# A change to a kernel

A Trainium2 kernel in raw Bass. Each change is traced through the code before it is run; then its result is given, and at the end why.

## The inputs

From the reference program:

~~~python
D_MODEL = 2048
BATCH = 1
SEQ = 256
DEPTH = 1
N_MIXERS = 3
EPS = 1e-6
SB_HEADS = 16
SB_HEAD_DIM = D_MODEL // SB_HEADS
SB_WIDTH = SB_HEADS * SB_HEAD_DIM
Q_BLOCK = 128
GM_CHUNK = 128
GM_GROUPS = 16
GM_WIDTH = D_MODEL
GM_GROUP_DIM = GM_WIDTH // GM_GROUPS
SSD_INNER = 2 * D_MODEL
SSD_HEAD_DIM = 64
SSD_HEADS = SSD_INNER // SSD_HEAD_DIM
SSD_GROUPS = 8
SSD_HPG = SSD_HEADS // SSD_GROUPS
SSD_STATE = 128
SSD_CONV = 4
SSD_CHUNK = 128
SSD_CONV_DIM = SSD_INNER + 2 * SSD_GROUPS * SSD_STATE
SSD_PROJ = SSD_INNER + SSD_CONV_DIM + SSD_HEADS
MLP_HIDDEN = 4 * D_MODEL
N_A = len(range(0, DEPTH, N_MIXERS))
N_B = len(range(1, DEPTH, N_MIXERS))
N_C = len(range(2, DEPTH, N_MIXERS))
DEPTH_2 = 2
MIX = D_MODEL
D_MLA = MIX // 2
D_CONV = MIX - D_MLA
N_HEADS = 8
NOPE_DIM = 128
ROPE_DIM = 64
V_DIM = D_MLA // N_HEADS
QK_DIM = NOPE_DIM + ROPE_DIM
Q_LORA = 512
KV_LORA = 256
ROPE_THETA = 10000.0
CONV_K = 31
_drawn_inputs = setup_inputs
def setup_inputs(seed=0):
    out = dict(first_inputs(seed))
    for name, value in second_inputs(seed + 1).items():
        if name != "x":
            out[name + "_2"] = value
    return out
def setup_inputs(seed=0):
    import zlib
    import numpy as np
    out = dict(_drawn_inputs(seed))
    spreads = {}
    factors = {'norm_mix_g': 3.837,
     'norm_mlp_g': 3.291,
     'sb_q_norm_g': 8.0,
     'sb_k_norm_g': 8.0,
     'ada_b_2': 4.893,
     'norm_g_2': 3.779,
     'q_lat_g_2': 8.0,
     'kv_lat_g_2': 8.0,
     'q_norm_g_2': 8.0,
     'k_norm_g_2': 8.0,
     'glu_b_2': 8.0,
     'dw_b_2': 8.0,
     'conv_ln_g_2': 5.456,
     'conv_ln_b_2': 8.0,
     'b_pw_2': 8.0}
    for name, (base, spread) in spreads.items():
        noise = np.random.default_rng([zlib.crc32(name.encode()), seed]).standard_normal(out[name].shape)
        drawn = base * np.exp(spread * noise) if base else spread * noise
        out[name] = __import__('jax').numpy.asarray(drawn.astype(out[name].dtype))
    for name, factor in factors.items():
        out[name] = (out[name] * factor).astype(out[name].dtype)
    return out
~~~

## The kernel

This version passes the check below. Parts that the changes do not touch are left out, as marked.

~~~python
import numpy as np
import concourse.bass as bass
from concourse import mybir
from collections import defaultdict
from contextlib import ExitStack
F32 = mybir.dt.float32
F32R = mybir.dt.float32r
I32 = mybir.dt.int32
ALU = mybir.AluOpType
ACT = mybir.ActivationFunctionType
AXX = mybir.AxisListType.X
K = 1024
EPS = 1e-6
D = 2048
NR, NH, LA = 5, 4, 3
# ... lines 16 to 18 left out
    def up(self, *name):
        self.n += self.step
        self.value[name] = self.n
        return self.sem, self.step
    def at(self, *name):
        return self.sem, self.value.get(name, 1)
class Banks:
    def __init__(self, P, first, ready, emptied):
        self.P, self.first, self.sem_ready, self.sem_emptied = P, first, ready, emptied
# ... lines 28 to 32 left out
    def ap(self, name):
        return self.P[:, self.first + self.use.get(name, 0) % 4, :]
    def filled(self, name):
        return self.sem_ready[self.use.get(name, 0) % 4], 1
    def ready(self, name):
        n = self.use.get(name, 0)
        return self.sem_ready[n % 4], n // 4 + 1
    def drained(self, name):
        return self.sem_emptied[self.use.get(name, 0) % 4], 1
    def emptied(self, name):
        n = self.use.get(name, 0)
        return self.sem_emptied[n % 4], n // 4 + 1
class Nothing:
    def wait_ge(self, *a, **k):
        return self
# ... lines 48 to 51 left out
        self.g, self.c, self.src, self.r0, self.k0, self.nk, self.c0, self.w = g, c, src, r0, k0, nk, c0, w
        self.first, self.last, self.pair, self.n = first, last, pair, n
        self.halves = g[0] == "z" and c < 4
def build(nc, A, out):
    ctx = ExitStack()
    with ctx:
        sem = lambda n: ctx.enter_context(nc.semaphore(n))
        at = [16640]
        def put(name, shape, dt=F32, off=None, align=32):
            size = int(np.prod(shape[1:])) * 4
            if off is None:
                off = at[0] = (at[0] + align - 1) // align * align
                at[0] += size
            return nc.alloc_sbuf_tensor_at(name, shape, dt, offset=off)
        RAW = put("RAW", [128, NR, 1024])
        WH = put("WH", [128, NH, 1024], F32R)
        WL = put("WL", [128, NH, 1024], F32R)
        X = put("X", [128, 2, D])
# ... lines 70 to 75 stand in the diff
        BL = put("BL", [128, 16, 256], F32R)
        oFB = at[0]
        FB = put("FB", [128, 4, 512])
        ACH = put("ACH", [128, 1024], F32R, off=oFB + 4 * K)
        oPB = at[0]
# ... lines 81 to 87 left out
        MOD = put("MOD", [128, 2, 48])
# ... lines 89 to 97 left out
        SCL = put("SCL", [128, 16], off=oCC)
        ST = put("ST", [128, 80])
        GQ = put("GQ", [128, 4])
        oS = (at[0] + 255) // 256 * 256
# ... lines 102 to 113 left out
        SQ = put("SQ", [128, 1024], off=oS + 8 * K)
        V1 = put("V1", [128, 2, 512], off=oS + 12 * K)
        QT1 = put("QT1", [128, 2, 4, 256], off=oS + 16 * K)
        TL = put("TL", [128, 4, 384], off=oS + 24 * K)
        TA = put("TA", [128, 4, 384], off=oS + 30 * K)
        TN = put("TN", [128, 4, 384], off=oS + 36 * K)
        TNH = put("TNH", [128, 4, 384], F32R, off=oS + 24 * K)
        TNL = put("TNL", [128, 4, 384], F32R, off=oS + 36 * K)
# ... lines 122 to 128 stand in the diff
        AG = put("AG", [128, 8, 64], off=oS + 35 * K)
        UT = put("UT", [128, 8, 286], off=oS)
        SQL = put("SQL", [128, 4, 512], off=oS)
        SMG = put("SMG", [128, 2, 1024], off=o2)
        SCG = put("SCG", [128, 2, 1024], off=o2 + 8 * K)
# ... lines 134 to 157 left out
        P = ctx.enter_context(nc.psum_tensor("P", [128, 8, 512], F32))
# ... lines 159 to 161 left out
        rows = [[("norm_mlp_g", 16), ("norm_g_2", 32), ("q_lat_g_2", 8), ("kv_lat_g_2", 4),
# ... lines 163 to 179 left out
        units, done, after, pairs_used, side = [], {}, defaultdict(list), [0, 0], [0]
        opened = {}
        def unit(g, c, src, r0, k0, nk, c0, w, first, last, pair=None):
            if first:
                p = side[0] if pair is None else pair
                side[0] = 1 - p
                opened[g, c] = (p, pairs_used[p])
                pairs_used[p] += 1
            done[g, c] = len(units)
            units.append(Unit(g, c, src, r0, k0, nk, c0, w, first, last, opened[g, c][0], opened[g, c][1]))
# ... lines 190 to 205 left out
        for cs in ((0, 1), (2, 3)):
            for lo, hi in ((0, 12), (12, 16)):
                for c in cs:
                    for k in range(lo, hi, 2):
                        unit("wo", c, A["sb_w_o"][0], k * 128, k, 2, 512 * c, 512, k == 0, k == 14)
        for c in range(4):
            d = done["wo", c]
            after[d] += [("x_add", "wo", c), ("x_square", "wo", c)]
            after[d + 2].append(("x_turn", "m1", 2 * c))
# ... lines 215 to 227 stand in the diff
                    unit(("m2", e), c, A["mlp_w_out"][0], e * 1024 + k * 128, k, 2, 512 * c, 512, k == 0, k == 6)
                if e < 7 or c < 3:
                    after[done[("m2", e), c]].append(("x_add", ("m2", e), c))
                if e == 7 and c < 3:
                    after[done[("m2", e), c]].append(("x_square", ("m2", e), c))
# ... lines 233 to 379 left out
        pair_emptied = [sem("pair_emptied0"), sem("pair_emptied1")]
        T = Banks(P, 4, [sem(f"bank_ready{i}") for i in range(4)], [sem(f"bank_emptied{i}") for i in range(4)])
        half_done, half_of = sem("half_done"), {("m2", 7): 1, ("ob", 0): 2, ("ob", 1): 3}
# ... lines 383 to 388 left out
        tally = lambda n: Tally(sem(n))
        first_h, first_l = tally("first_high"), tally("first_low")
        one_r, ada_h, ada_l, ada_row = tally("ones_rounded"), tally("ada_high"), tally("ada_low"), tally("ada_row")
        un_r, tn_high, tn_low = tally("sum_masks_rounded"), tally("sb_neg_high"), tally("sb_neg_low")
        cols, c_act, angle_d, angle_a = tally("columns"), tally("c_act"), tally("angle_vec"), tally("angle_sin")
        sq_sum, ms, rstd = tally("square_sums"), tally("mean_square"), tally("rstd")
# ... lines 395 to 401 stand in the diff
        q_sq, q_ms, q_rstd, q_rot, rot = tally("q_squares"), tally("q_mean"), tally("q_rstd"), tally("q_rotated"), tally("rotating")
        k_sq, k_ms, k_rs, k_nrm, k_rope = tally("k_squares"), tally("k_mean"), tally("k_rstd"), tally("k_scale"), tally("k_rope")
        rope_zero = tally("rope_rows_cleared")
        mx, ex, rcp, o_high = tally("score_max"), tally("score_exp"), tally("score_recip"), tally("o_high")
        conv_d, x_mid, p_bias, p_gated = tally("conv"), tally("x_half_added"), tally("p_biased"), tally("p_gated")
# ... lines 407 to 413 stand in the diff
            p, n = opened[g, c]
            return pair_emptied[p], n + 1
        def psum(g, c, t, w=512):
            return P[:, 2 * opened[g, c][0] + t, 0:w]
        flat = lambda ap: ap.rearrange("p a b -> p (a b)")
        tiles = lambda ap: ap.rearrange("p (a b) -> p a b", b=128)
        low_of = {"qkv": (AH, AL), "wo": (BH, BL), "m1": (AH, AL)}
# ... lines 421 to 431 left out
        def tensor_program(e):
            def bank(name):
                n = T.take(name)
                if n >= 4:
                    e.wait_ge(T.sem_emptied[n % 4], n // 4)
                return T.ap(name)
            def turn(pb, src, i, kt, last=None):
                for t in range(2):
                    m = e.transpose(pb[:, (2 * i + t) * 128:(2 * i + t + 1) * 128], src[:, t, kt * 128:(kt + 1) * 128], IDN)
                return m
            def x_turn(g, i):
                pb = bank(("x_turn", g, i))
                e.wait_ge(*((s_x1, 16) if (g, i) == ("qkv", 1) else x_ready[g, i // 2]))
                turn(pb, X, 0, 2 * i)
                turn(pb, X, 1, 2 * i + 1).then_inc(*T.filled(("x_turn", g, i)))
            def x_first(k):
                pb = bank(("x_first", k))
                e.wait_ge(s_x[0], 16)
                turn(pb, X, 0, k).then_inc(*T.filled(("x_first", k)))
# ... lines 451 to 466 left out
            def ada_sum(l, pc):
# ... lines 468 to 471 left out
                for i in range(2):
                    pb = bank(("ada", l, pc, i))
                    e.matmul(pb, ONR[:, :], ACH[:, i * 512:(i + 1) * 512], start=True, stop=False)
                    e.matmul(pb, ONR[:, :], ACL[:, slot, i * 512:(i + 1) * 512], start=False, stop=True).then_inc(*T.filled(("ada", l, pc, i)))
            def mod_turn(l):
                pb = bank(("mod", l))
                e.wait_ge(s_mods, 16 * (l + 1))
                e.transpose(pb[:, 0:48], MR[0:48, :], CST[0:48, 0:48]).then_inc(*T.filled(("mod", l)))
            def qk_turn(j, kind):
                e.wait_ge(*qk_done.at(j, kind))
                for hp in range(2):
# ... lines 483 to 485 left out
                    m.then_inc(*T.filled(("qk", j, kind, hp)))
            def sb_scores(j, hp):
                for kind in range(2):
                    e.wait_ge(*T.emptied(("qk", j, kind, hp)))
                for h in (2 * hp, 2 * hp + 1):
# ... lines 491 to 493 left out
                    m.then_inc(*T.filled(("z", j, h)))
            def sb_sums(j, hp):
# ... lines 496 to 502 left out
                for h, pb in zip(heads, pbs):
                    e.matmul(pb[:, 128:256], NGR[:, :], TNH[:, h, 256:384], start=False, stop=False, skip_group_check=True)
                    m = e.matmul(pb[:, 128:256], NGR[:, :], TNL[:, h, 256:384], start=False, stop=True, skip_group_check=True)
                    m.then_inc(*T.filled(("sum", j, h)))
            def sb_out(j, hp):
                pb = bank(("av", j, hp))
                e.wait_ge(*emptied("qkv", 3 * j + 2))
                for i in range(2):
                    h = 2 * hp + i
                    e.wait_ge(*a_mask.at(j, h))
                    o = pb[:, i * 256:(i + 1) * 256]
                    v0, v1 = V1[:, 0, h * 128:(h + 1) * 128], V1[:, 1, h * 128:(h + 1) * 128]
                    e.matmul(o[:, 0:128], v0, TA[:, h, 0:128], start=True, stop=True)
# ... lines 516 to 526 stand in the diff
                for k in range(4):
                    m = e.matmul(pb[:, k * 128:(k + 1) * 128], X[:, t, (4 * q + k) * 128:(4 * q + k + 1) * 128], DG[:, t, :], start=True, stop=True)
                m.then_inc(*T.filled(("h", l, t, q)))
            def glu(l, ct):
                pb = bank(("glu", l, ct))
                U = (U0, U1)[ct // 2 % 2]
                e.wait_ge(*emptied(("z", l), ct // 2))
                turn(pb, U, 0, ct % 2)
                turn(pb, U, 1, 2 + ct % 2).then_inc(*T.filled(("glu", l, ct)))
            def lat_turn(l, c, i):
# ... lines 537 to 540 left out
                turn(pb, src, 1, 2 * i + 1).then_inc(*T.filled(("lat", l, c, i)))
            def att_turn(l, g, which):
# ... lines 543 to 553 left out
                m.then_inc(*T.filled(("tt", l, g, which)))
            def att_scores(l, g, h):
# ... lines 556 to 563 left out
                m.then_inc(*T.filled(("sc", l, g, h)))
# ... lines 565 to 570 left out
            def att_out(l, g):
# ... lines 572 to 579 left out
                m.then_inc(*T.filled(("ao", l, g)))
            def att_back(l, g):
# ... lines 582 to 585 left out
                turn(pb, src, 1, 1).then_inc(*T.filled(("ab", l, g)))
            def ln_mean(l):
                pb = bank(("lnm", l))
                for part in range(2):
                    e.wait_ge(*ln_d.at(l, "sum", part))
                for i, x in enumerate((FB[:, 2, 0:256], FB[:, 3, 0:256], FB[:, 3, 256:512])):
                    m = e.matmul(pb[:, 0:256], ONE, x, start=i == 0, stop=i == 2)
                m.then_inc(*T.filled(("lnm", l)))
            def ln_var(l):
# ... lines 595 to 600 left out
                m.then_inc(*T.filled(("lnv", l)))
            def ln_scale(l):
# ... lines 603 to 606 left out
                m.then_inc(*T.filled(("lnr", l)))
            def gate_row(l):
                pb = bank(("gate", l))
                e.wait_ge(*T.emptied(("mod", l)))
                e.transpose(pb[0:16, 0:128], MOD[:, l, 32:48], IDN).then_inc(*T.filled(("gate", l)))
            def p_turn(l, c, i):
                pb = bank(("pt2", l, c, i))
                e.wait_ge(*p_gated.at(l, c))
# ... lines 615 to 632 stand in the diff
                    e.wait_ge(*T.emptied(("lat", g[1], 4 if g[0] == "q" else 5, k // 2)))
                elif g[0] == "p":
                    e.wait_ge(*ul_low.at(g[1], k // 2))
                elif g[0] == "oa":
                    e.wait_ge(*T.emptied(("ab", g[1], k // 2)))
# ... lines 638 to 647 left out
            e.transpose(pb[:, 0:16], VR[0:16, 0, :], CST[0:16, 0:16]).then_inc(*T.filled(("mix", 0)))
# ... lines 649 to 653 left out
            def enter(n):
                u = units[n]
                if u.first and u.n:
                    e.wait_ge(pair_emptied[u.pair], u.n)
                if u.c == 0:
                    await_rows(u.g, u.k0)
                if n:
                    e.wait_ge(w_low, n + 1)
            def rows(n, k, t):
                u, s = units[n], n % NH
                H, L = low_of[u.g]
                if u.g[0] == "z" and u.c == 0:
                    l, kt = u.g[1], u.k0 + k
                    e.wait_ge(*h_low.at(l, t, kt // 4, kt // 2 % 2 if kt < 4 else 0))
                if n == 0 and t == 0:
                    e.wait_ge(*T.emptied(("x_first", k)))
                    e.wait_ge(*((w_low, 1) if k else first_l.at(0)))
                wh, wl = WH[:, s, k * u.w:(k + 1) * u.w], WL[:, s, k * u.w:(k + 1) * u.w]
                o = P[:, 2 * u.pair + t, 0:u.w]
                xh, xl = H[:, u.k0 + k, t * 128:(t + 1) * 128], L[:, u.k0 + k, t * 128:(t + 1) * 128]
# ... lines 674 to 679 stand in the diff
                        tasks[name](*a)
            def two_by_row(n):
                layer = L0.index(n) if n in L0 else None
                enter(n)
                for k in range(2):
                    rows(n, k, 0)
                if layer is not None:
                    h_turn(layer, 1, 0)
# ... lines 688 to 692 left out
                else:
                    h_turn(layer, 1, 1)
                for i in range(2):
                    rows(n + i, 0, 1)
                    rows(n + i, 1, 1).then_inc(unit_done, 1)
                    side_tasks(n + i)
            for n, u in enumerate(units):
                if n in by_row:
# ... lines 701 to 709 stand in the diff
            def wait_chunk(g, c):
                e.wait_ge(unit_done, done[g, c] + 1)
            scratch_free = []
            def square_sum(scratch, x, total, tally, *name, scale=1.0):
                if scratch_free:
                    e.wait_ge(*scratch_free.pop())
                e.activation(scratch, x, ACT.Square, scale=scale, accum_out=total).then_inc(*tally.up(*name))
                scratch_free.append(tally.at(*name))
            def x_turn(g, i):
                gain = VC[:, 0:16] if g == "qkv" else col["norm_mlp_g"]
                e.wait_ge(*(T.emptied(("mix", 0)) if g == "qkv" else cols.at("rest")))
                if g == "m1":
                    e.wait_ge(unit_done, done["qkv", 11] + 1)
                e.wait_ge(*T.ready(("x_turn", g, i)))
# ... lines 724 to 727 left out
            def x_first(k):
# ... lines 729 to 732 left out
                e.activation(AH[:, k, :], pb[:, 0:256], ACT.Copy, scale=VC[:, k:k + 1]).then_inc(*x_high.up("first", k))
            def w_first(k):
                e.wait_ge(*((raw_second, 16) if k else (raw[0], landed[0])))
                h = slice(512 * k, 512 * k + 512)
                e.activation(WH[:, 0, h], RAW[:, 0, h], ACT.Copy).then_inc(*((w_high, 1) if k else first_h.up(0)))
# ... lines 738 to 748 left out
            def x_end_square(g, t):
# ... lines 750 to 762 left out
            def qk_evict(j, kind):
# ... lines 764 to 770 left out
                m.then_inc(pair_emptied[opened["qkv", 3 * j + kind][0]], 1)
            def v_evict(j):
                wait_chunk("qkv", 3 * j + 2)
# ... lines 774 to 777 left out
                m.then_inc(pair_emptied[opened["qkv", 3 * j + 2][0]], 1)
            def qk_turn(j, kind):
                e.wait_ge(*cols.at("gq"))
                sc = GQ[:, 0:1] if kind == 0 else col["sb_k_norm_g"]
                for hp in range(2):
# ... lines 783 to 786 left out
                    e.activation(flat(QT1[:, kind, 2 * hp:2 * hp + 2, :]), T.ap(name), ACT.Copy, scale=sc).then_inc(*T.drained(name))
            def sb_scores(j, hp):
                for h in (2 * hp, 2 * hp + 1):
# ... lines 790 to 792 left out
                    e.activation(TL[:, h, :], T.ap(("z", j, h))[:, 0:384], ACT.Abs).then_inc(*lnexp.up(j, h, "abs"))
                    e.wait_ge(*lnexp.at(j, h, "abs"))
                    e.activation(TL[:, h, :], TL[:, h, :], ACT.Exp, scale=-1.0).then_inc(*lnexp.up(j, h, "exp"))
                    e.wait_ge(*lnexp.at(j, h, "exp"))
                    e.activation(TL[:, h, :], TL[:, h, :], ACT.Ln, bias=1.0).then_inc(*lnexp.up(j, h, "ln"))
            def sb_high(j, hp):
                if j == 0 and hp == 0:
                    e.wait_ge(s_cst, 16)
                    e.activation(UNR[:, :], UN, ACT.Copy)
                    e.activation(NGR[:, :], NG, ACT.Copy).then_inc(*un_r.up(0))
                for h in (2 * hp, 2 * hp + 1):
                    e.wait_ge(*tn_mask.at(j, h))
                    e.activation(TNH[:, h, :], TN[:, h, :], ACT.Copy).then_inc(*tn_high.up(j, h))
            def sb_sums(j, hp):
                for h in (2 * hp, 2 * hp + 1):
                    e.wait_ge(*T.emptied(("sum", j, h)))
                    e.activation(TA[:, h, :], TA[:, h, :], ACT.Exp).then_inc(*a_exp.up(j, h))
            def sb_out(j, hp):
                e.wait_ge(*T.ready(("av", j, hp)))
# ... lines 812 to 835 stand in the diff
            def h_first(l, t, i):
                e.wait_ge(*(T.emptied(("h", l, t, 0)) if i else h_full.at(l, t)))
                h_high_half(l, t, 2 * i, 2, (l, t, 0, i))
            def h_shift(l, t, q):
                name = ("h", l, t, q)
# ... lines 841 to 843 left out
                for j in range(4):
                    kt = 4 * q + j
                    m = e.activation(FB[:, buffer(t, q), j * 128:(j + 1) * 128], T.ap(name)[:, j * 128:(j + 1) * 128], ACT.Identity,
                                     scale=SCL[:, kt:kt + 1], bias=MOD[:, l, kt:kt + 1])
                m.then_inc(*T.drained(name))
            def h_split(l, t, q):
                e.wait_ge(*T.emptied(("h", l, t, q)))
                h_high_half(l, t, 4 * q, 4, (l, t, q, 0))
            def z_evict(l, c):
                g = ("z", l)
                wait_chunk(g, c)
                drained = (pair_emptied[opened[g, c][0]], 1)
                if c < 4:
                    dst = (U0, U1)[c % 2]
                    if c > 1:
                        e.wait_ge(*T.ready(("glu", l, 2 * c - 3)))
                    e.activation(dst[:, 0, :], psum(g, c, 0), ACT.Copy)
                    e.activation(dst[:, 1, :], psum(g, c, 1), ACT.Copy).then_inc(*drained)
                elif c == 4:
                    e.activation(NQ[:, 0, :], psum(g, c, 0), ACT.Copy)
                    e.activation(NQ[:, 1, :], psum(g, c, 1), ACT.Copy).then_inc(*drained)
# ... lines 865 to 867 left out
                elif c == 5:
# ... lines 869 to 871 left out
                    m.then_inc(*drained)
# ... lines 873 to 882 left out
            def glu(l, ct):
# ... lines 884 to 889 left out
            def lat_turn(l, c, i):
# ... lines 891 to 907 left out
            def k_evict(l, g):
                wait_chunk(("k", l), g)
                e.wait_ge(*lat_r.at(l, 5))
                for t in range(2):
                    for h in range(2):
                        square_sum(FB[:, 3, 0:128], psum(("k", l), g, t)[:, h * 256:h * 256 + 128], ST[:, 32 + 2 * t + h:33 + 2 * t + h], k_sq, l, g, 2 * t + h,
                                   scale=ST[:, 18 + t:19 + t])
# ... lines 915 to 919 left out
            def k_scale(l, g):
                e.wait_ge(*k_nrm.at(l, g))
                for t in range(2):
                    for h in range(2):
                        m = e.activation(KV[:, t, h * 256:h * 256 + 128], psum(("k", l), g, t)[:, h * 256:h * 256 + 128], ACT.Copy,
                                         scale=ST[:, 32 + 2 * t + h:33 + 2 * t + h])
                m.then_inc(pair_emptied[opened[("k", l), g][0]], 1)
            def att_turn(l, g, which):
# ... lines 928 to 941 left out
            def att_scores(l, g, h):
# ... lines 943 to 973 left out
            def gate_row(l):
# ... lines 975 to 977 left out
                e.activation(GR[:, :], T.ap(("gate", l))[0:16, 0:128], ACT.Copy).then_inc(*T.drained(("gate", l)))
                e.wait_ge(*T.emptied(("gate", l)))
                e.dma_start(gates[l, :].rearrange("(r p) -> r p", p=128), GR[:, :]).then_inc(s_row[l], 16)
            def ada_high(l, pc):
                slot = (6 * l + pc) % 2
                if l == 0 and pc == 0:
                    e.activation(ONR[:, :], ONE, ACT.Copy).then_inc(*one_r.up(0))
# ... lines 985 to 988 left out
                e.activation(ACH[:, :], ACC2[:, slot, :], ACT.Copy).then_inc(*ada_h.up(l, pc))
            def ada_row_(l, pc):
# ... lines 991 to 993 left out
                for i in range(2):
                    name, p = ("ada", l, pc, i), 32 * i
                    e.wait_ge(*T.ready(name))
                    e.activation(ROW[p:p + 1, :], T.ap(name)[p:p + 1, :], ACT.Copy).then_inc(*T.drained(name))
# ... lines 998 to 1005 left out
            def p_turn(l, c, i):
                kt = 8 + 4 * c + 2 * i
                e.wait_ge(*T.ready(("pt2", l, c, i)))
                e.activation(flat(BH[:, kt:kt + 2, :]), T.ap(("pt2", l, c, i)), ACT.Copy).then_inc(*p_high.up(l, c, i))
            def high(n):
                i = items.index(("w", n))
                size = units[n].nk * units[n].w
                e.wait_ge(raw[i % NR], landed[i])
                if n >= NH:
# ... lines 1015 to 1021 stand in the diff
            def highs(step):
                for i in split[step]:
                    kind, n = items[i]
                    if kind == "w" and n and n - 2 not in L0:
                        high(n)
            e.dma_start(CST[:, 0:128], A["consts"][:, 0:128]).then_inc(s_idn, 16)
            e.dma_start(VR[0:16, 0, :], A["norm_mix_g"].rearrange("a (r p) -> (a r) p", p=128)).then_inc(s_gain, 16)
# ... lines 1029 to 1037 left out
        def vector_program(e):
            def fma(o, x, s, y, op0, op1):
                return e.scalar_tensor_tensor(out=o, in0=x, scalar=s, in1=y, op0=op0, op1=op1)
            def low(o, x, h):
                return e.tensor_tensor(o, x, h.bitcast(F32), ALU.subtract)
            def scaled_low(L, H, pb, gain, kt, name):
                for k in range(2):
                    m = fma(L[:, kt + k, :], pb[:, k * 256:(k + 1) * 256], gain[:, kt + k:kt + k + 1], H[:, kt + k, :].bitcast(F32), ALU.mult, ALU.subtract)
                m.then_inc(*T.drained(name))
            def x_turn(g, i):
                gain = VC[:, 0:16] if g == "qkv" else col["norm_mlp_g"]
                e.wait_ge(*(T.emptied(("mix", 0)) if g == "qkv" else cols.at("rest")))
                e.wait_ge(*x_high.at(g, i))
                scaled_low(AL, AH, T.ap(("x_turn", g, i)), gain, 2 * i, ("x_turn", g, i))
            def x_first(k):
                h = slice(512 * k, 512 * k + 512)
                e.wait_ge(*((w_high, 1) if k else first_h.at(0)))
                low(WL[:, 0, h], RAW[:, 0, h], WH[:, 0, h]).then_inc(*((w_low, 1) if k else first_l.up(0)))
                e.wait_ge(*x_high.at("first", k))
# ... lines 1057 to 1065 stand in the diff
                if t == 0:
                    e.wait_ge(half_done, half_of[g])
                else:
                    e.wait_ge(unit_done, done[g, 3] + 1)
                if g[0] == "ob":
                    e.wait_ge(*x_mid.at(g[1], 3, 1))
                    m = e.tensor_tensor(FB[:, t, :], part, G[:, 1536:2048], ALU.mult)
# ... lines 1073 to 1079 stand in the diff
                    m.then_inc(*(x_done.up(1, 3, t) if g == ("ob", 1) else x_end.up(g, t)))
            def rms_part(g):
                for c in range(3):
                    e.wait_ge(*sq_sum.at(g, c, 1))
                e.tensor_reduce(ST[:, 72:74], ST[:, 64:72].rearrange("p (a b) -> p a b", b=4)[:, :, 0:3], AXX, ALU.add).then_inc(*ms.up(g, "sum"))
                e.wait_ge(*ms.at(g, "sum"))
                e.tensor_scalar(ST[:, 72:74], ST[:, 72:74], 1.0 / D, EPS, ALU.mult, ALU.add).then_inc(*ms.up(g, "part"))
            def rms_end(g, t):
                e.wait_ge(*sq_sum.at(g, 3, t))
                e.wait_ge(*ms.at(g, "part"))
                fma(ST[:, 60 + t:61 + t], ST[:, 67 + 4 * t:68 + 4 * t], 1.0 / D, ST[:, 72 + t:73 + t], ALU.mult, ALU.add).then_inc(*ms.up(g, t))
            def rms(g):
                e.wait_ge(*sq_sum.at(g, 3, 1))
                e.wait_ge(*ms.at(g, "part"))
                fma(ST[:, 60:62], ST[:, 67:72:4], 1.0 / D, ST[:, 72:74], ALU.mult, ALU.add).then_inc(*ms.up(g))
            def columns():
# ... lines 1096 to 1099 left out
                e.tensor_copy(VC[:, 178:274], pb[:, 256:352]).then_inc(*T.drained(("columns", 0)))
# ... lines 1101 to 1103 left out
            def taps():
                e.wait_ge(*T.ready(("columns", 1)))
                e.wait_ge(s_cst, 16)
                e.tensor_copy(DW[:, :, :, :].rearrange("p a b c -> p (a b c)"), T.ap(("columns", 1))[:, 0:496]).then_inc(*T.drained(("columns", 1)))
# ... lines 1108 to 1113 left out
                chain(e.tensor_scalar(kk, kk, 12582912.0, None, ALU.add), "up")
                chain(e.tensor_scalar(kk, kk, -12582912.0, None, ALU.add), "whole")
                r1, cur = 2 * np.pi, ang
                for i in range(3):
                    part = np.float32(r1)
                    if i < 2:
                        part = np.uint32(part.view(np.uint32) & np.uint32(0xFFFF8000)).view(np.float32)
# ... lines 1121 to 1131 left out
            def mod_turn(l):
                e.wait_ge(*T.ready(("mod", l)))
                e.tensor_tensor(MOD[:, l, :], T.ap(("mod", l))[:, 0:48], col["ada_b_2"][:, 48 * l:48 * l + 48], ALU.add).then_inc(*T.drained(("mod", l)))
            def qk_norm(j, kind):
                o = 8 + 24 * kind
                e.wait_ge(*qk_sq.at(j, kind))
                e.tensor_reduce(ST[:, o:o + 8], SQ[:, :].rearrange("p (a d) -> p a d", d=128), AXX, ALU.add).then_inc(*qk_red.up(j, kind))
                e.wait_ge(*qk_red.at(j, kind))
                e.tensor_scalar(ST[:, o + 8:o + 16], ST[:, o:o + 8], 1.0 / 128, EPS, ALU.mult, ALU.add).then_inc(*qk_ms.up(j, kind))
            def sb_scores(j, hp):
                for h in (2 * hp, 2 * hp + 1):
                    z = T.ap(("z", j, h))[:, 0:384]
                    e.wait_ge(*lnexp.at(j, h, "ln"))
# ... lines 1145 to 1147 left out
                    fma(TN[:, h, :], z, 0.0, TL[:, h, :], ALU.max, ALU.add).then_inc(*T.drained(("z", j, h)))
            def sb_high(j, hp):
# ... lines 1150 to 1152 left out
            def sb_sums(j, hp):
                for h in (2 * hp, 2 * hp + 1):
                    e.wait_ge(*T.ready(("sum", j, h)))
                    e.wait_ge(*T.emptied(("z", j, h)))
                    e.tensor_tensor(TA[:, h, :], T.ap(("sum", j, h))[:, 0:384], TA[:, h, :], ALU.add).then_inc(*T.drained(("sum", j, h)))
            def sb_out(j, hp):
# ... lines 1159 to 1168 stand in the diff
                if l == 0:
                    e.wait_ge(s_row[1], 16)
                fma(SCL[:, :], MOD[:, l, 16:32], 1.0, of("norm_g_2", 16, l), ALU.add, ALU.mult).then_inc(*scl.up(l))
            def h_diag_(l, t):
                e.wait_ge(*rstd.at(("ob", 0) if l else ("m2", 7), t))
                e.tensor_scalar(DG[:, t, :], IDN, ST[:, 74 + t:75 + t], None, ALU.mult).then_inc(*h_diag.up(l, t))
            def h_scale(l, f, kt, name, j):
                return e.tensor_scalar(f[:, j * 128:(j + 1) * 128], T.ap(name)[:, j * 128:(j + 1) * 128], SCL[:, kt:kt + 1], MOD[:, l, kt:kt + 1], ALU.mult, ALU.add)
# ... lines 1177 to 1179 left out
            def h_begin(l, t, i):
# ... lines 1181 to 1185 left out
                m.then_inc(*(T.drained(name) if i else h_full.up(l, t)))
            def h_first(l, t, i):
                e.wait_ge(*h_high.at(l, t, 0, i))
                h_lower(t, FB[:, buffer(t, 0), :], 2 * i, 2 * i, 2).then_inc(*h_low.up(l, t, 0, i))
            def h_split(l, t, q):
                name, f = ("h", l, t, q), FB[:, buffer(t, q), :]
                if on_vector(t, q):
# ... lines 1193 to 1195 left out
                    m.then_inc(*T.drained(name))
                e.wait_ge(*h_high.at(l, t, q, 0))
                h_lower(t, f, 4 * q, 0, 4).then_inc(*h_low.up(l, t, q, 0))
            def pads_(l):
                e.wait_ge(*T.ready(("h", l, 7)))
                e.memset(UT[:, :, 0:30], 0.0).then_inc(*pads.up(l))
# ... lines 1202 to 1204 left out
            def rope_tables(l):
# ... lines 1206 to 1226 left out
            def glu(l, ct):
# ... lines 1228 to 1244 left out
            def lat_turn(l, c, i):
# ... lines 1246 to 1271 left out
            def att_scores(l, g, h):
# ... lines 1273 to 1324 left out
            def ln_centre(l):
# ... lines 1326 to 1330 left out
                for i in range(2):
                    e.wait_ge(*ln_a.at(l, 2 * i + 1))
                    e.tensor_tensor(SQL[:, 2 * i, :], SQL[:, 2 * i, :], SQL[:, 2 * i + 1, :], ALU.add).then_inc(*ln_d.up(l, "pair", i))
                e.wait_ge(*ln_d.at(l, "pair", 1))
                e.tensor_tensor(SQL[:, 0, :], SQL[:, 0, :], SQL[:, 2, :], ALU.add).then_inc(*ln_d.up(l, "squares"))
            def ln_rstd(l):
                e.wait_ge(*T.ready(("lnv", l)))
                e.tensor_scalar(ST[:, 76:78], T.ap(("lnv", l))[:, 0:2], 1.0 / 1024, EPS, ALU.mult, ALU.add).then_inc(*T.drained(("lnv", l)))
            def ln_scale(l):
                e.wait_ge(*T.ready(("lnr", l)))
                rstd = T.ap(("lnr", l))[:, 0:256].rearrange("p (a n) -> p a n", a=1).to_broadcast([128, 4, 256])
                for i in range(2):
                    ca = CA[:, 4 * i:4 * i + 4, :]
                    e.tensor_tensor(ca, ca, rstd, ALU.mult).then_inc(*(T.drained(("lnr", l)) if i else ln_d.up(l, "normed")))
            def ln_act(l, cp):
                e.wait_ge(*ul_high.at(l, cp))
                low(flat(ULL[:, 2 * cp:2 * cp + 2, :]), SQL[:, cp, :], flat(ULH[:, 2 * cp:2 * cp + 2, :])).then_inc(*ul_low.up(l, cp))
            def p_evict(l, c):
                e.wait_ge(unit_done, done[("p", l), c] + 1)
# ... lines 1350 to 1353 left out
                e.tensor_tensor(MP[:, 0, :], psum(("p", l), c, 0), BR[:, c * 512:(c + 1) * 512], ALU.add).then_inc(*p_bias.up(l, c))
                e.tensor_tensor(MP[:, 1, :], psum(("p", l), c, 1), BR[:, c * 512:(c + 1) * 512], ALU.add).then_inc(pair_emptied[opened[("p", l), c][0]], 1)
# ... lines 1356 to 1359 left out
            def p_turn(l, c, i):
                kt = 8 + 4 * c + 2 * i
                e.wait_ge(*p_high.at(l, c, i))
                low(flat(BL[:, kt:kt + 2, :]), T.ap(("pt2", l, c, i)), flat(BH[:, kt:kt + 2, :])).then_inc(*T.drained(("pt2", l, c, i)))
            def o_add(l, part, c):
# ... lines 1365 to 1368 left out
                elif c:
                    e.wait_ge(*x_mid.at(l, c - 1, 1))
                e.wait_ge(unit_done, done[g, c] + 1)
                e.tensor_tensor(FB[:, 0, :], psum(g, c, 0), G[:, c * 512:(c + 1) * 512], ALU.mult)
                e.tensor_tensor(FB[:, 1, :], psum(g, c, 1), G[:, c * 512:(c + 1) * 512], ALU.mult).then_inc(pair_emptied[opened[g, c][0]], 1)
                e.wait_ge(*emptied(g, c))
                for t in range(2):
# ... lines 1376 to 1382 stand in the diff
            def lows(step):
                for i in split[step]:
                    kind, n = items[i]
                    r = RAW[:, i % NR, :]
                    if kind == "w" and n == 0:
                        continue
                    if kind == "w":
                        size = units[n].nk * units[n].w
                        e.wait_ge(w_high, n + 1)
                        low(WL[:, n % NH, 0:size], r[:, 0:size], WH[:, n % NH, 0:size]).then_inc(w_low, 1)
                    else:
                        l, pc, kt = n
# ... lines 1395 to 1402 left out
                        else:
                            e.wait_ge(ada_used, ada_of(l, pc, kt))
                            fma(acc, r, CC[:, kt:kt + 1], acc, ALU.mult, ALU.add).then_inc(ada_used, 1)
            e.memset(FB[:, 0, 0:256], 0.0).then_inc(warm, 1)
            e.wait_ge(*T.ready(("mix", 0)))
            e.tensor_copy(VC[:, 0:16], T.ap(("mix", 0))[:, 0:16]).then_inc(*T.drained(("mix", 0)))
# ... lines 1409 to 1415 left out
        def pool_program(e):
# ... lines 1417 to 1420 left out
            def rms(g):
                e.wait_ge(*ms.at(g))
                power(ST[:, 74:76], ST[:, 60:62], 2).then_inc(*rstd.up(g))
# ... lines 1424 to 1442 left out
            def sb_scores(j, hp):
# ... lines 1444 to 1446 left out
            def sb_sums(j, hp):
# ... lines 1448 to 1471 left out
        def sync_program(e):
            x_in = A["x"][0].rearrange("(t p) d -> p t d", p=128)
            def rows(l):
                e.wait_ge(s_row[l], 16)
                e.wait_ge(unit_done, zend[l])
                e.dma_start(G[:, :], gates[l:l + 1, :].to_broadcast([128, D])).then_inc(s_gate, 16)
                e.dma_start(BR[:, :], A["b_pw_2"][l:l + 1, :].to_broadcast([128, 1024])).then_inc(s_bias, 16)
            def load(i):
# ... lines 1480 to 1497 left out
                else:
                    l, pc, kt = n
# ... lines 1500 to 1529 left out
        T.n = 0
# ... lines 1531 to 1577 left out
~~~

## The check

Each version is built for the chip and then run in the instruction-level simulator with its race detector on. The run must end, and the outputs must be finite and agree with the reference within bounds. A version can fail by a data race, a semaphore race, a deadlock, NaN or inf, wrong values, a read of memory that it has not written, or a refusal by the build. The simulator fills memory that was never written with NaN and refuses most reads of bytes that still belong to an earlier tile. The race detector takes semaphore waits and drains, with what follows from them, as order. Queue order serves between TensorE's matmuls and transposes, except in the row-tile case below; on another engine it does not order a compute instruction's write after an earlier compute instruction's read, whatever the distance. It also counts as data races, when nothing orders them, two engines on one PSUM bank and 32-partition quadrant, reads included; two matmuls from different row tiles of one tiling mode into one bank and quadrant; and two Pool instructions in which different Q7 cores both read or both write the same 16 partitions, the cores being counted from each operand's start partition. A wait on an engine's compute instruction covers its earlier compute instructions. Most reads of SBUF or PSUM bytes last written under another tensor's name are refused, padding included.

## Change 1, to the kernel above

~~~diff
--- before.py
+++ after.py
@@ -70,6 +70,7 @@
         oA = at[0]
         AH = put("AH", [128, 16, 256], F32R)
         AL = put("AL", [128, 16, 256], F32R)
+        AHL = put("AHL", [128, 2, 16, 256], F32R, off=oA)
         oBH = at[0]
         BH = put("BH", [128, 16, 256], F32R)
         oBL = at[0]
@@ -122,7 +123,7 @@
         ROW = put("ROW", [33, 512], off=oS + 42 * K)
         ACC2 = put("ADA", [128, 2, 1024], off=oS + 44 * K)
         ACL = put("ADL", [128, 2, 1024], F32R, off=oS + 44 * K)
-        RN = put("RN", [128, 2, 2, 512], off=oS + 16 * K)
+        HID = put("HID", [128, 4, 2, 256], off=oS + 16 * K)
         VR = put("VR", [128, 3, 128], off=oS + 24 * K)
         DR = put("DR", [31, 2, 1024], off=oS + 26 * K)
         PI = put("PI", [128, 2], I32, off=oS + 34 * K)
@@ -215,13 +216,17 @@
             after[d + 3].append(("x_turn", "m1", 2 * c + 1))
         after[done["wo", 3]] += [("rms_part", "wo"), ("rms", "wo")]
         def m1_units(e):
-            for c in (2 * e, 2 * e + 1):
-                for k in range(0, 16, 2):
-                    unit("m1", c, A["mlp_w_in"][0], k * 128, k, 2, c * 512, 512, k == 0, k == 14)
+            for cs in (((0, 1),) if e == 0 else ()) + tuple((c,) for c in range(4 * e + (2 if e == 0 else 0), 4 * e + 4)):
+                for lo, hi in ((0, 12), (12, 16)):
+                    for c in cs:
+                        for k in range(lo, hi, 4):
+                            unit("m1", c, A["mlp_w_in"][0], k * 128, k, 4, c * 256, 256, k == 0, k == 12)
+            for c in range(4 * e, 4 * e + 4):
                 d = done["m1", c]
                 after[d].append(("hid_evict", c))
-                after[d + 1].append(("hid_turn", c, 0))
-                after[d + 2].append(("hid_turn", c, 1))
+                after[d + 1].append(("hid_split", c))
+            if e == 0:
+                after[done["m1", 2]].append(("rms_square",))
         def m2_units(e):
             for c in range(4):
                 for k in range(0, 8, 2):
@@ -395,7 +400,7 @@
         x_high, x_end, x_gated, h_diag, h_full, h_high, h_low, scl = tally("x_high"), tally("x_end"), tally("x_gated"), tally("h_diag"), tally("h_full"), tally("h_high"), tally("h_low"), tally("mod_scale")
         qk_sq, qk_ms, qk_done, qk_red = tally("qk_squares"), tally("qk_mean"), tally("qk_normed"), tally("qk_reduced")
         lnexp, tn_mask, a_exp, a_mask, bh_high = tally("sb_log"), tally("sb_neg"), tally("sb_exp"), tally("sb_att"), tally("att_high")
-        hid_sq, hid_high, hid_low = tally("hid_square"), tally("hid_high"), tally("hid_low")
+        rstd_sq, hid_part, hid_sq, hid_high, hid_low = tally("rstd_squared"), tally("hid_low_part"), tally("hid_square"), tally("hid_high"), tally("hid_low")
         pads, tabs, sig = tally("pads"), tally("tables"), tally("sigmoid")
         lat_sq, lat_ms, lat_r, lat_high = tally("lat_squares"), tally("lat_mean"), tally("lat_rstd"), tally("lat_high")
         kr_sq, kr_ms, kr_rot = tally("krope_squares"), tally("krope_mean"), tally("krope_rotated")
@@ -407,7 +412,7 @@
         ln_d, ln_a, ln_p, ul_high, ul_low, gact = tally("ln_dve"), tally("ln_square"), tally("ln_rstd"), tally("ul_high"), tally("ul_low"), tally("gate_silu")
         p_high, x_done = tally("p_high"), tally("x_added")
         tallies = [un_r, tn_high, tn_low, first_h, first_l, one_r, ada_h, ada_l, ada_row, cols, c_act, angle_d, angle_a, sq_sum, ms, rstd, x_high, x_end, x_gated, h_diag, h_full, h_high, h_low, scl, qk_sq, qk_ms, qk_done, qk_red,
-                   lnexp, tn_mask, a_exp, a_mask, bh_high, hid_sq, hid_high, hid_low, pads, tabs, sig, lat_sq, lat_ms, lat_r, lat_high,
+                   lnexp, tn_mask, a_exp, a_mask, bh_high, rstd_sq, hid_part, hid_sq, hid_high, hid_low, pads, tabs, sig, lat_sq, lat_ms, lat_r, lat_high,
                    kr_sq, kr_ms, kr_rot, q_sq, q_ms, q_rstd, q_rot, rot, k_sq, k_ms, k_rs, k_nrm, k_rope, rope_zero, mx, ex, rcp, o_high, conv_d, x_mid, p_bias, p_gated,
                    ln_d, ln_a, ln_p, ul_high, ul_low, gact, p_high, x_done]
         def emptied(g, c):
@@ -516,11 +521,6 @@
                     e.matmul(o[:, 128:256], v0, TA[:, h, 128:256], start=True, stop=False)
                     m = e.matmul(o[:, 128:256], v1, TA[:, h, 256:384], start=False, stop=True)
                 m.then_inc(*T.filled(("av", j, hp)))
-            def hid_turn(c, i):
-                pb = bank(("hid", c, i))
-                e.wait_ge(*emptied("m1", c))
-                turn(pb, RN[:, c % 2, :, :], 0, 2 * i)
-                turn(pb, RN[:, c % 2, :, :], 1, 2 * i + 1).then_inc(*T.filled(("hid", c, i)))
             def h_turn(l, t, q):
                 pb = bank(("h", l, t, q))
                 e.wait_ge(*h_diag.at(l, t))
@@ -615,18 +615,21 @@
                 turn(pb, MP, 0, 2 * i)
                 turn(pb, MP, 1, 2 * i + 1).then_inc(*T.filled(("pt2", l, c, i)))
             tasks = dict(x_turn=x_turn, columns=columns, taps=taps, ada_sum=ada_sum, mod_turn=mod_turn, qk_turn=qk_turn, sb_scores=sb_scores, sb_sums=sb_sums, sb_out=sb_out,
-                         hid_turn=hid_turn, h_turn=h_turn, glu=glu, lat_turn=lat_turn, att_turn=att_turn, att_scores=att_scores,
+                         h_turn=h_turn, glu=glu, lat_turn=lat_turn, att_turn=att_turn, att_scores=att_scores,
                          att_flip=att_flip, att_out=att_out, att_back=att_back, ln_mean=ln_mean, ln_var=ln_var, ln_scale=ln_scale,
                          gate_row=gate_row, p_turn=p_turn)
             def await_rows(g, k):
                 if (g, k) == ("qkv", 0):
                     pass
-                elif g in ("qkv", "m1"):
+                elif g == "qkv":
                     e.wait_ge(*T.emptied(("x_turn", g, k // 2)))
+                elif g == "m1":
+                    e.wait_ge(*T.emptied(("x_turn", g, k // 2)))
+                    e.wait_ge(*T.emptied(("x_turn", g, k // 2 + 1)))
                 elif g == "wo":
                     e.wait_ge(*T.emptied(("av", k // 4, k // 2 % 2)))
                 elif g[0] == "m2":
-                    e.wait_ge(*hid_low.at(2 * g[1] + k // 4, k // 2 % 2))
+                    e.wait_ge(*hid_low.at(4 * g[1] + k // 2))
                 elif g[0] == "z":
                     pass
                 elif g[0] in ("q", "k"):
@@ -674,6 +677,17 @@
                 e.matmul(o, xh, wh, start=u.first and k == 0, stop=False)
                 e.matmul(o, xh, wl, start=False, stop=False)
                 return e.matmul(o, xl, wh, start=False, stop=u.last and k == u.nk - 1)
+            def turned_unit(n):
+                u, s = units[n], n % NH
+                for k in range(u.nk):
+                    for i in range(2):
+                        w, o, kt = slice(k * 256 + i * 128, k * 256 + (i + 1) * 128), P[:, 2 * u.pair + i, :], u.k0 + k
+                        last = u.last and k == u.nk - 1
+                        both = lambda: e.matmul(o.rearrange("p (x n) -> p x n", x=2), WH[:, s, w], AHL[:, :, kt, :], start=u.first and k == 0, stop=last, skip_group_check=True)
+                        lower = lambda: e.matmul(o[:, 0:256], WL[:, s, w], AH[:, kt, :], start=False, stop=False, skip_group_check=True)
+                        for f in (lower, both) if last else (both, lower):
+                            m = f()
+                return m
             def side_tasks(n):
                 for name, *a in after[n]:
                     if name in tasks:
@@ -701,9 +715,12 @@
                     two_by_row(n)
                 elif n - 1 not in by_row:
                     enter(n)
-                    for k in range(u.nk):
-                        for t in range(2):
-                            m = rows(n, k, t)
+                    if u.g == "m1":
+                        m = turned_unit(n)
+                    else:
+                        for k in range(u.nk):
+                            for t in range(2):
+                                m = rows(n, k, t)
                     m.then_inc(unit_done, 1)
                     side_tasks(n)
         def scalar_program(e):
@@ -812,24 +829,16 @@
                 kt = 4 * j + 2 * hp
                 e.activation(flat(BH[:, kt:kt + 2, :]), T.ap(("av", j, hp)), ACT.Copy).then_inc(*bh_high.up(j, hp))
             def hid_evict(c):
-                if c == 0:
-                    e.wait_ge(*rstd.at("wo"))
                 wait_chunk("m1", c)
                 if c > 1:
-                    e.wait_ge(*T.ready(("hid", c - 2, 1)))
-                e.activation(RN[:, c % 2, 0, :], psum("m1", c, 0), ACT.Relu, scale=ST[:, 74:75])
-                m = e.activation(RN[:, c % 2, 1, :], psum("m1", c, 1), ACT.Relu, scale=ST[:, 75:76])
-                m.then_inc(pair_emptied[opened["m1", c][0]], 1)
-            def hid_turn(c, i):
-                ee, f = c // 2, (2 * c + i) % 2
-                e.wait_ge(*T.ready(("hid", c, i)))
-                if c:
-                    e.wait_ge(*hid_low.at(c - 1, i))
-                e.activation(FB[:, f, :], T.ap(("hid", c, i)), ACT.Square).then_inc(*T.drained(("hid", c, i)))
+                    e.wait_ge(*emptied("m1", c - 2))
+                p = 2 * opened["m1", c][0]
+                e.activation(HID[:, c % 2, :, :], P[:, p:p + 2, 256:512], ACT.Copy).then_inc(*hid_part.up(c))
+            def hid_split(c):
+                ee, kt = c // 4, 2 * (c % 8)
+                e.wait_ge(*hid_sq.at(c))
                 e.wait_ge(unit_done, (done[("m2", ee - 2), 3] if ee >= 2 else done["wo", 3]) + 1)
-                e.wait_ge(*T.emptied(("hid", c, i)))
-                kt = 8 * (ee % 2) + 4 * (c % 2) + 2 * i
-                e.activation(flat(BH[:, kt:kt + 2, :]), FB[:, f, :], ACT.Copy).then_inc(*hid_high.up(c, i))
+                e.activation(flat(BH[:, kt:kt + 2, :]), FB[:, c % 2, :], ACT.Copy).then_inc(*hid_high.up(c))
             def h_high_half(l, t, kt, n, name):
                 f = FB[:, buffer(t, kt // 4), kt % 4 * 128:(kt % 4 + n) * 128].rearrange("p (k n) -> p k n", k=n)
                 e.activation(AH[:, kt:kt + n, t * 128:(t + 1) * 128], f, ACT.Copy).then_inc(*h_high.up(*name))
@@ -1015,7 +1024,7 @@
                     e.wait_ge(unit_done, n - NH + 1)
                 e.activation(WH[:, n % NH, 0:size], RAW[:, i % NR, 0:size], ACT.Copy).then_inc(w_high, 1)
             tasks = dict(x_turn=x_turn, x_square=x_square, columns=columns, angles=angles, qk_evict=qk_evict, v_evict=v_evict, qk_turn=qk_turn,
-                         sb_scores=sb_scores, sb_high=sb_high, sb_sums=sb_sums, sb_out=sb_out, hid_evict=hid_evict, hid_turn=hid_turn, h_split=h_split, h_first=h_first, h_shift=h_shift, x_end_square=x_end_square, high=high,
+                         sb_scores=sb_scores, sb_high=sb_high, sb_sums=sb_sums, sb_out=sb_out, hid_evict=hid_evict, hid_split=hid_split, h_split=h_split, h_first=h_first, h_shift=h_shift, x_end_square=x_end_square, high=high,
                          z_evict=z_evict, glu=glu, lat_turn=lat_turn, q_evict=q_evict, k_evict=k_evict, k_scale=k_scale, att_turn=att_turn, att_scores=att_scores,
                          att_flip=att_flip, att_back=att_back, ln_centre=ln_centre, ln_act=ln_act, gate_act=gate_act,
                          gate_row=gate_row, ada_high=ada_high, ada_row=ada_row_, mod_load=mod_load, p_turn=p_turn)
@@ -1057,9 +1066,11 @@
                 fma(AL[:, k, :], T.ap(("x_first", k))[:, 0:256], VC[:, k:k + 1], AH[:, k, :].bitcast(F32), ALU.mult, ALU.subtract).then_inc(*T.drained(("x_first", k)))
             def x_add(g, c):
                 e.wait_ge(unit_done, done[g, c] + 1)
+                if g == ("m2", 0) and c == 0:
+                    e.wait_ge(*rstd_sq.at("wo"))
                 for t in range(2):
                     o = X[:, t, c * 512:(c + 1) * 512]
-                    m = e.tensor_tensor(o, o, psum(g, c, t), ALU.add)
+                    m = e.tensor_tensor(o, o, psum(g, c, t), ALU.add) if g == "wo" else fma(o, psum(g, c, t), ST[:, 76 + t:77 + t], o, ALU.mult, ALU.add)
                 m.then_inc(pair_emptied[opened[g, c][0]], 1)
             def x_end_(g, t):
                 o, part = X[:, t, 1536:2048], psum(g, 3, t)
@@ -1073,7 +1084,7 @@
                     m.then_inc(*((pair_emptied[opened[g, 3][0]], 1) if t else x_gated.up(g)))
                     e.wait_ge(*(emptied(g, 3) if t else x_gated.at(g)))
                     part = FB[:, t, :]
-                m = e.tensor_tensor(o, o, part, ALU.add)
+                m = fma(o, part, ST[:, 76 + t:77 + t], o, ALU.mult, ALU.add) if g[0] == "m2" else e.tensor_tensor(o, o, part, ALU.add)
                 if g[0] == "m2" and t:
                     m.then_inc(pair_emptied[opened[g, 3][0]], 1)
                 else:
@@ -1159,10 +1170,20 @@
                 kt = 4 * j + 2 * hp
                 e.wait_ge(*bh_high.at(j, hp))
                 low(flat(BL[:, kt:kt + 2, :]), T.ap(("av", j, hp)), flat(BH[:, kt:kt + 2, :])).then_inc(*T.drained(("av", j, hp)))
-            def hid_turn(c, i):
-                kt = 8 * (c // 2 % 2) + 4 * (c % 2) + 2 * i
-                e.wait_ge(*hid_high.at(c, i))
-                low(flat(BL[:, kt:kt + 2, :]), FB[:, (2 * c + i) % 2, :], flat(BH[:, kt:kt + 2, :])).then_inc(*hid_low.up(c, i))
+            def rms_square():
+                e.wait_ge(*rstd.at("wo"))
+                e.tensor_tensor(ST[:, 76:78], ST[:, 74:76], ST[:, 74:76], ALU.mult).then_inc(*rstd_sq.up("wo"))
+            def hid_evict(c):
+                p = 2 * opened["m1", c][0]
+                v = HID[:, 2 + c % 2, :, :]
+                e.wait_ge(*hid_part.at(c))
+                e.tensor_tensor(v, P[:, p:p + 2, 0:256], HID[:, c % 2, :, :], ALU.add).then_inc(pair_emptied[opened["m1", c][0]], 1)
+                e.wait_ge(*emptied("m1", c))
+                fma(FB[:, c % 2, :], flat(v), 0.0, flat(v), ALU.max, ALU.mult).then_inc(*hid_sq.up(c))
+            def hid_split(c):
+                kt = 2 * (c % 8)
+                e.wait_ge(*hid_high.at(c))
+                low(flat(BL[:, kt:kt + 2, :]), FB[:, c % 2, :], flat(BH[:, kt:kt + 2, :])).then_inc(*hid_low.up(c))
             def mod_scale(l):
                 e.wait_ge(*T.emptied(("mod", l)))
                 e.wait_ge(s_row[l], 16)
@@ -1376,7 +1397,7 @@
                     o = X[:, t, c * 512:(c + 1) * 512]
                     e.tensor_tensor(o, o, FB[:, t, :], ALU.add).then_inc(*(x_done if part else x_mid).up(l, c, t))
             tasks = dict(x_turn=x_turn, x_add=x_add, rms=rms, rms_end=rms_end, x_end=x_end_, h_diag=h_diag_, h_begin=h_begin, h_first=h_first, columns=columns, taps=taps, ada_low=ada_low, mod_turn=mod_turn, qk_norm=qk_norm, sb_scores=sb_scores, sb_high=sb_high, sb_sums=sb_sums,
-                         sb_out=sb_out, hid_turn=hid_turn, mod_scale=mod_scale, h_split=h_split, rms_part=rms_part, pads=pads_, rope_tables=rope_tables,
+                         sb_out=sb_out, rms_square=rms_square, hid_evict=hid_evict, hid_split=hid_split, mod_scale=mod_scale, h_split=h_split, rms_part=rms_part, pads=pads_, rope_tables=rope_tables,
                          glu=glu, z_evict=z_evict, lat_turn=lat_turn, q_rope=q_rope, k_rstd=k_rstd, k_scale=k_scale,
                          att_scores=att_scores, att_recip=att_recip, att_out=att_out, att_back=att_back, conv=conv, ln_sum=ln_sum, ln_centre=ln_centre,
                          ln_rstd=ln_rstd, ln_scale=ln_scale, ln_act=ln_act, p_evict=p_evict, p_turn=p_turn, o_add=o_add)
~~~

### Trace

1. Hunks in order.
 - Allocation: new name `AHL` `[128, 2, 16, 256]` F32R at `oA`, over `AH` and `AL`. `RN` (8 KiB at `oS + 16 * K`) becomes `HID` (16 KiB, same start).
 - Units: m1 becomes 32 chunks of 256 columns, `nk` 4, with chunks 0 and 1 interleaved. New tasks `hid_split` and `rms_square`.
 - Tallies: `rstd_sq` and `hid_part` are added and listed.
 - TensorE: `hid_turn` is removed, `await_rows` changes for m1 and m2, and `turned_unit` is added.
 - ScalarE: `hid_evict` copies half of each bank, `hid_split` makes BH.
 - VectorE: `rms_square`, `hid_evict`, `hid_split`; `x_add` and `x_end_` for m2 multiply by `ST[:, 76:78]`.

2. Units and weights. One m1 unit has 4 × 256 = 1024 weight columns per partition, which is exactly one WH, WL or RAW slot. `turned_unit` takes `slice(k * 256 + i * 128, ...)`: k=0, i=0 gives 0:128 and k=3, i=1 gives 896:1024. The load lines are left out, so the RAW layout for `nk` 4 is not shown. The slot size fits.

3. Does m1 start before its rows are turned? Call done["wo", 3] d. The units after d are c0 k=0, 4, 8, then c1 k=0, 4, 8, then c0 k=12 at d+7 and c1 k=12 at d+8. The turns 2c and 2c+1 sit at done["wo", c]+2 and +3. Chunk 3 ends two units after chunk 2, so turn 4 is at d, turn 5 at d+1, turn 6 at d+2 and turn 7 at d+3. Unit k=0 waits for turns 0 and 1, k=4 for 2 and 3, k=8 (at d+3) for 4 and 5, and k=12 (at d+7) for 6 and 7. Each turn is issued earlier on TensorE than the wait that needs it. No cycle arises. Only `u.c == 0` waits, and c1's units follow c0's of the same k, so they are covered.

4. PSUM arithmetic of `turned_unit`. For unit k0=0, k=0: `both` has start=True and writes 512 fp32 columns, one whole bank `2 * u.pair + i`. The half 0:256 holds WHᵀ·AH and 256:512 holds WHᵀ·AL. `lower` adds WLᵀ·AH on 0:256. In the last trip (k0=12, k=3) `lower` precedes `both`, which stops. One start per bank and group clears the bits of the bank, as the Trainium skill's PSUM page describes, and no other group is open in that bank. The moving operand of 512 is within the TensorE limit, and both operands are F32R. The values would be right: the sum of the two halves is the three-product form.

5. Who writes the bytes that `both` reads? The operand is `AHL[:, :, kt, :]`, a tensor of its own made by `put("AHL", [128, 2, 16, 256], F32R, off=oA)`. Its bytes: AH is 16 × 256 × 4 = 16384 bytes from `oA`, AL the next 16384, and AHL the 32768 of both. The address is therefore the wanted one. The writes of the rows for m1 are: ScalarE `x_turn` into AH (its lines are left out, but VectorE reads `AH[:, kt + k, :]` after `x_high`), and VectorE `scaled_low(AL, AH, ...)`, whose `fma(L[:, kt + k, :], ...)` writes under the name AL. The first-layer writes `AH[:, k, :]` and `AL[:, k, :]` and the later `h_high_half` are also under AH. No line of the diff writes `AHL`: its only uses are the `put` and the `both` lambda.

6. Does that matter? The check states that most reads of bytes last written under another tensor's name are refused. At the first m1 unit `AHL[:, 0, 0, :]` was last written as AH and `AHL[:, 1, 0, :]` last written as AL by the fma drained for turn 0. The waits in `await_rows` order these writes before the read, so this is not a race. It is a read through a name that owns none of the data. Elsewhere overlaid names such as `ACL` over `ACC2` are filled before use: `ACL` differs from `ADA` in name, and a low step precedes its matmul. A slice or rearrangement of one tensor would keep its name, but AHL is a separate allocation. This stands as a failure.

7. HID buffers and ordering. ScalarE `hid_evict(c)` copies `P[:, p:p+2, 256:512]` to `HID[:, c % 2]`, both shaped `[128, 2, 256]`, after `wait_chunk`. VectorE waits `hid_part`, so the two engines read the banks one after the other, then increments `pair_emptied`, once per chunk. For c=2, ScalarE waits `emptied("m1", 0)`, which covers the VectorE read of HID slot 0. Is VectorE's rewrite of slot 2 ordered after `fma` of c=0 read it? `hid_part(2)` follows ScalarE's `hid_split(0)`, which waited `hid_sq.at(0)`; ordered.

8. FB slots. For c=2, `fma` writes `FB[:, 0, :]`. ScalarE's read in `hid_split(0)` is covered because VectorE waited `hid_high.at(0)`. VectorE's own read in `low` of c=0 precedes tensor_tensor(2), and the wait `emptied("m1", 2)` is on that later VectorE instruction, which covers earlier ones. Closed by that wait. At d(c0)+1 the list is `hid_split(0)` then `hid_evict(1)`, in the order appended.

9. BH and BL. kt is 2 × (c % 8): c=0 gives 0, c=7 gives 14, c=31 gives 14. Group e uses 8 × (e % 2) onward. ScalarE waits for `("m2", ee - 2)` chunk 3 before reuse. m2 waits `hid_low.at(4 * g[1] + k // 2)`: k=0, 2, 4, 6 give all four chunks of e. Closed.

10. The scale. relu(r·v)² equals r²·relu(v)² for r positive, and tokens are partitions in the m2 output. `rms_square` writes `ST[:, 76:78]`, awaited by `rstd_sq` before the first m2 add; the later adds follow that wait. The new fma has one tensor input in PSUM and one in SBUF, which the Trainium skill's PSUM page allows. The fma in `hid_evict` reads SBUF only.

11. HID growth. It ends at `oS + 32 * K` and now covers VR (24 KiB) and part of DR (26 KiB). `x_turn` of m1 waits `cols.at("rest")`; where `taps` is placed and when DR is loaded is left out, so no claim is made. No total SBUF space is added, since AHL and HID use given offsets.

12. Weighing. Task order, waits, banks and arithmetic hold in the printed lines. The AHL read in the first matmul of the first m1 unit is met on every schedule, before any HID access, and those bytes carry the names AH and AL. The forecast is a refused read at that matmul. The doubt left is whether the DR overlay also fails, which would come later.

Verdict before the run: it reads memory that it has not written, or goes out of bounds (chance of passing: 12 in 100).

### Result

The version read memory that it had not written, or went out of bounds.

~~~text
RuntimeError: Attempt to read data for sbuf tensor AHL_55 (id: 12) accessed memory that's potentially conflicting with
  - AH_53 (line 65, 
~~~

## Trying a fix

Steps 5 and 6 found it: the refused read is that of `AHL_55` (id 12), and the first conflicting owner listed is `AH_53`, with line 65; the rest is cut. The repair must give `AH`, `AL` and `AHL` one allocation, so that existing writes own the pair.

~~~diff
--- before.py
+++ after.py
@@ -69,7 +69,6 @@
         X = put("X", [128, 2, D])
         oA = at[0]
-        AH = put("AH", [128, 16, 256], F32R)
-        AL = put("AL", [128, 16, 256], F32R)
-        AHL = put("AHL", [128, 2, 16, 256], F32R, off=oA)
+        AHL = put("AHL", [128, 2, 16, 256], F32R)
+        AH, AL = AHL[:, 0, :, :], AHL[:, 1, :, :]
         oBH = at[0]
         BH = put("BH", [128, 16, 256], F32R)
~~~

Writes through either half now belong to `AHL`, at the same addresses and with the same 32 KiB taken, so the paired read is owned. Slicing a slice already occurs, as in `psum(...)[:, ...]`. `HID` holds 2048 floats, 8 KiB, so it ends at 24 KiB, before `VR`. What remains is a left-out use of `AH` that needs a tensor rather than a slice, or a fault in the new loads or `FB` reuse that the first error hid. Chance of passing: 84 in 100.

The patched version passed the check.

The run confirms that one allocation for `AHL`, `AH` and `AL` ends the refusal, and that no later fault fails the check; the patched version was not run on a chip. The patch only quiets the check: addresses, instructions and waits stay the same. It gives up no overlap and no part of the change. No other printed place shows the same slip. The forecast's remaining doubts were a left-out use of `AH`, the new loads, whose lines are left out, and the reuse of `FB`; the passing run removed them for the check.

## Why change 1 failed

The deciding rule comes from the stated check: most reads of bytes last written under another tensor's name are refused. Before the change, `rows` read these operands through `AH` and `AL` themselves, the names under which they were written.

The data was already in place, and the `T.emptied(("x_turn", ...))` waits already ordered it. By the printed code only the checker objects; on a chip the read would find the intended bytes (not run).

The trace in hindsight. Steps 5 and 6 decided it, and both the message and the passing run bear them out.

Step 1 is false in "`HID` (16 KiB": 4 × 2 × 256 × 4 = 8192 bytes, 8 KiB, the size of `RN`. Step 11 is false in "It ends at `oS + 32 * K` and now covers VR": it ends at `oS + 24 * K`, where `VR` begins, so it touches neither `VR` nor `DR`. Step 12's doubt "whether the DR overlay also fails" rests on the same slip; the arithmetic removes it, and the patched version keeps the same `HID`.

Step 5 is false in one detail: the first-layer write `AL[:, k, :]` is under `AL`, not under `AH`; the forecast does not depend on it. Step 6's remark that a low step precedes the matmul on `ACL` rests on left-out lines.

To carry over. When a change places a tensor over bytes of other tensors, check under which name the bytes that it reads were last written; under this checker that must, for most reads, be the tensor that reads them, for instance by making the old names views of the new tensor.
